# A change to a kernel

A Trainium2 kernel in raw Bass. Each change is traced through the code before it is run; then its result is given, and at the end why.

## The inputs

From the reference program:

~~~python
D_MODEL = 1024
BATCH = 1
SEQ = 256
DEPTH = 1
GRID_W = 64
CTX_LEN = 256
RMS_EPS = 1e-6
N_MOD = 6
NA_HEADS = 8
NA_HEAD_DIM = 64
NA_WIDTH = NA_HEADS * NA_HEAD_DIM
WIN_ROWS = 8
WIN_COLS = 16
NA_QCB = 16
NA_KCB = 32
HG_HEADS = 4
HG_DK = 128
HG_DV = 128
HG_KEY_WIDTH = HG_HEADS * HG_DK
HG_WIDTH = HG_HEADS * HG_DV
HG_CHUNK = 64
GQA_Q_HEADS = 8
GQA_KV_HEADS = 2
GQA_HEAD_DIM = 64
GQA_Q_WIDTH = GQA_Q_HEADS * GQA_HEAD_DIM
GQA_KV_WIDTH = GQA_KV_HEADS * GQA_HEAD_DIM
GQA_BLOCK = 128
ROPE_THETA = 10000.0
N_BRANCHES = 3
BRANCH_W = 512
N_GROUPS = 4
EXPERTS_PER_GROUP = 4
N_EXPERTS = N_GROUPS * EXPERTS_PER_GROUP
TOP_K = 2
EXPERT_HIDDEN = 512
IN_SPLITS = (NA_WIDTH, NA_WIDTH, NA_WIDTH,
             HG_KEY_WIDTH, HG_KEY_WIDTH, HG_KEY_WIDTH, HG_WIDTH, HG_WIDTH,
             GQA_Q_WIDTH, GQA_KV_WIDTH, GQA_KV_WIDTH,
             D_MODEL, D_MODEL, D_MODEL)
kernel_name = 'hybrid_na_hgrn2_gqa_hmoe_dit'
_drawn_inputs = setup_inputs
def setup_inputs(seed: int = 0) -> dict:
    key = jax.random.key(seed)
    ks = iter(jax.random.split(key, 32))
    d = D_MODEL
    def nrm(shape, s):
        return jax.random.normal(next(ks), shape, jnp.float32) * s
    return {
        'x': nrm((BATCH, SEQ, d), 1.0),
        'c': nrm((BATCH, d), 1.0),
        'ctx': nrm((BATCH, CTX_LEN, d), 1.0),
        'c_ctx': nrm((d,), 1.0),
        'w_ada': nrm((DEPTH, d, N_MOD * d), 0.5 * d ** -0.5),
        'b_ada': nrm((DEPTH, N_MOD * d), 0.02),
        'g_mix': 1.0 + nrm((DEPTH, d), 0.1),
        'g_ffn': 1.0 + nrm((DEPTH, d), 0.1),
        'w_in': nrm((DEPTH, d, IN_COLS), d ** -0.5),
        'na_rpb': nrm((DEPTH, NA_HEADS, 2 * WIN_ROWS - 1, 2 * WIN_COLS - 1), 0.1),
        'hg_lb_logits': nrm((DEPTH, 2, HG_KEY_WIDTH), 1.0),
        'hg_norm_g': 1.0 + nrm((DEPTH, HG_DV), 0.1),
        'gqa_qnorm_g': 1.0 + nrm((DEPTH, GQA_HEAD_DIM), 0.1),
        'gqa_knorm_g': 1.0 + nrm((DEPTH, GQA_HEAD_DIM), 0.1),
        'w_branch': nrm((DEPTH, N_BRANCHES, BRANCH_W, d), BRANCH_W ** -0.5),
        'w_out': nrm((DEPTH, d, d), d ** -0.5),
        'w_group_router': nrm((DEPTH, d, N_GROUPS), d ** -0.5),
        'b_group_router': nrm((DEPTH, N_GROUPS), 0.01),
        'w_expert_router': nrm((DEPTH, d, N_EXPERTS), d ** -0.5),
        'b_expert_router': nrm((DEPTH, N_EXPERTS), 0.01),
        'w_exp_gate': nrm((DEPTH, N_EXPERTS, d, EXPERT_HIDDEN), d ** -0.5),
        'w_exp_up': nrm((DEPTH, N_EXPERTS, d, EXPERT_HIDDEN), d ** -0.5),
        'w_exp_down': nrm((DEPTH, N_EXPERTS, EXPERT_HIDDEN, d), EXPERT_HIDDEN ** -0.5),
        'g_final': 1.0 + nrm((d,), 0.1),
    }
def setup_inputs(seed=0):
    import zlib
    import numpy as np
    out = dict(_drawn_inputs(seed))
    spreads = {}
    factors = {'b_ada': 3.642,
     'g_mix': 2.972,
     'na_rpb': 8.0,
     'hg_norm_g': 4.031,
     'gqa_qnorm_g': 8.0,
     'gqa_knorm_g': 8.0,
     'b_group_router': 53.874,
     'b_expert_router': 64.0,
     'g_ffn': 4.481}
    for name, (base, spread) in spreads.items():
        noise = np.random.default_rng([zlib.crc32(name.encode()), seed]).standard_normal(out[name].shape)
        drawn = base * np.exp(spread * noise) if base else spread * noise
        out[name] = jnp.asarray(drawn.astype(out[name].dtype))
    for name, factor in factors.items():
        out[name] = (out[name] * factor).astype(out[name].dtype)
    return out
~~~

## The kernel

This version passes the check below. Parts that the changes do not touch are left out, as marked.

~~~python
import numpy as np
import concourse.bass as bass
from concourse import mybir
from concourse.alu_op_type import AluOpType as ALU
from contextlib import ExitStack
F32 = mybir.dt.float32
I32 = mybir.dt.int32
I8 = mybir.dt.int8
ACT = mybir.ActivationFunctionType
AX = mybir.AxisListType
P = 128
D = 1024
KD = D // P
L = 256
NT = L // P
GRID = 64
ROWS = L // GRID
WR, WC = 8, 16
HD = 64
NH = 8
HGH = 4
NE = 16
NG = 4
EPG = NE // NG
EH = 512
KH = EH // P
BW = NH * HD
CAP = 64
PAIRS = NE // 2
MAXPASS = L // CAP
EPS = 1e-6
QSCALE = HD ** -0.5
NEG = -1e30
RB = ROWS + 2
ROUTES = NG + NE
FRONT = ["ff", "fb", "hq", "hg", "hi", "nk", "nq", "nv", "gq", "gkv"]
# ... lines 37 to 47 stand in the diff
MIX_K = KD // MIXES
def taken(n):
# ... lines 50 to 60 left out
FILLS = [f for g in FRONT if g[:3] != "out" for f in group_fills(g)]
FILLS += [(f"out{i}", t, "dve") for t in range(NT) for i in range(2)]
PBANKS = 3
WARM = (7, 4, 1, 3)
BANK_OF = [7 if f[:2] == ("ff", 3) else n % PBANKS for n, f in enumerate(FILLS)]
ROW_GROUPS = (4, 5, 10, 11)
POOLED = (6, 7, 8, 9, 4, 5, 10, 11)
# ... lines 68 to 76 left out
UNITS = [(k, t, c) for k in ("na", "gq") for t in range(NT) for c in range(4)]
# ... lines 78 to 88 left out
def ada_in_step(i):
    return [POOLED[i]] if 0 <= i < LOOP_SUMS else []
# ... lines 91 to 95 left out
def shared_no(name, i=0):
    return SHARED.index((name, i))
# ... lines 98 to 104 stand in the diff
        shared = banks[3:5]
        score = banks[5:7]
        pv_bank = banks[7]
        route_bank = (banks[7], banks[6])
        def at(start, *dims):
            n = int(np.prod(dims))
            v = sb[:, start:start + n]
            if len(dims) == 2:
                v = v.rearrange("p (a b) -> p a b", b=dims[1])
            if len(dims) == 3:
                v = v.rearrange("p (a b c) -> p a b c", b=dims[1], c=dims[2])
            return v
        slot = [at(i * SLOT, SLOT) for i in range(9)]
# ... lines 118 to 142 left out
        C0 = F0 + 8192
# ... lines 144 to 147 left out
        x_nat = at(C0 + 2048, NT, D)
# ... lines 149 to 156 left out
        h_sb = at(C0, KD, P)
        g_last = at(C0 + 4096, D)
        he = at(C0 + 5120, EH)
        sl = at(C0 + 5632, EH)
        heT = at(C0 + 6656, KH, P)
        y_sb = at(C0 + 7168, D)
        S0 = at(C0 + 7168, 8, P)
        row2 = at(C0 + 7168, D)
        bT = at(C0 + 8192, 4, L)
        na_q = at(C0 + 9216, 4, L)
        aT = na_q
        slot.append(at(C0 + 8192, SLOT))
        gq = at(C0 + 10240, NT, 512)
        gqT = at(C0 + 11264, 4, L)
# ... lines 171 to 178 stand in the diff
        def keep(n, *dims):
            v = at(pos[0], *dims) if dims else at(pos[0], n)
            pos[0] += n
            assert pos[0] <= TOTAL, pos[0]
            return v
        small = keep(SMALL)
        def sm(name):
# ... lines 186 to 191 stand in the diff
        lower, span = keep(8), keep(8)
# ... lines 193 to 200 stand in the diff
        zeros = at(C0 + 512, 256)
        ones_now = at(C0 + 768, P)
        r_all = keep(2 * ROUTES, NT, ROUTES)
        r_gm, r_gs, r_sm = keep(2), keep(2), keep(2)
        r_m1, r_m2, r_w1, r_w2, r_d = keep(2), keep(2), keep(2), keep(2), keep(2)
        r_shift, r_const = keep(KD * ROUTES, KD, ROUTES), keep(ROUTES)
        x1_part, x1_bias = keep(4), keep(2)
        r_t, r_sel, r_eg = keep(8, NT, NG), keep(8, NT, NG), keep(8, NT, NG)
        r_em, r_et = keep(32, NT, NE), keep(32, NT, NE)
        oh1, oh2 = keep(32, NT, NE), keep(32, NT, NE)
        member, comb, posm = keep(32, NT, NE), keep(32, NT, NE), keep(32, NT, NE)
        count, over = keep(1), keep(3)
# ... lines 213 to 227 stand in the diff
        masks = ctx.enter_context(nc.sbuf_tensor("masks", [P, LEVELS - 1, P], I8))
        passes = ctx.enter_context(nc.sbuf_tensor("passes", [1, 1], I32))
        def sem(name):
            return ctx.enter_context(nc.semaphore(name))
# ... lines 232 to 238 left out
        w_in_ = [sem(f"weights_in{i}") for i in range(SLOTS)]
        w_used = sem("weights_used")
        ada_in, ada_part_used, ada_summed = [sem("ada_in0"), sem("ada_in1")], sem("ada_part_used"), sem("ada_summed")
# ... lines 242 to 252 left out
        g_sum, g_root, g_rec, gqa_ready = sem("g_sum"), sem("g_root"), sem("g_rec"), sem("gqa_ready")
# ... lines 254 to 259 left out
        x1_ready, x1_sum, x1_root, xn_ready = sem("x1_ready"), sem("x1_sum"), sem("x1_root"), sem("xn_ready")
        x1_bias_ready, x1_rec = sem("x1_bias_ready"), sem("x1_rec")
        xT_ready = sem("xT_ready")
# ... lines 263 to 266 left out
        choice_ready = sem("choice_ready")
        token_of_ready, token_sum, token_rows_ready = sem("token_of_ready"), sem("token_sum"), sem("token_rows_ready")
# ... lines 269 to 276 stand in the diff
        he_ready, turned, heT_ready = sem("he_ready"), sem("hidden_turned"), sem("heT_ready")
        down_ready, y_out = sem("down_ready"), sem("y_out")
# ... lines 279 to 287 left out
            eng.wait_ge(out_by[who], count_)
        def ada_place(g):
# ... lines 290 to 295 stand in the diff
            return v[:, :, :, 0, :].rearrange("p s b m -> p b s m")
        @block.sync
        def _(sp):
# ... lines 299 to 324 stand in the diff
                sp.dma_start(ada_mix[g].rearrange("p a b -> p (a b)"), d["ada_mix"][g, :, :]).then_inc(mix_in[g], 16)
                cols = slice(1024 * g, 1024 * g + 1024)
                sp.dma_start(slot[0][:, cols], d["front_w"][0, :, cols]).then_inc(ff_in[g], 16)
# ... lines 328 to 330 left out
            for n, name in enumerate(FRONT):
                if name == "ff":
                    continue
                if earlier(n):
# ... lines 335 to 344 stand in the diff
                if name == "hq":
# ... lines 346 to 351 left out
                if name in PARTS_AFTER:
                    for q in range(PARTS * PARTS_AFTER.index(name), PARTS * PARTS_AFTER.index(name) + PARTS):
                        if q > 1:
                            sp.wait_ge(ada_part_used, q - 1)
                        sp.dma_start(ada_part[q % 2], d["ada_w"][q, :, :]).then_inc(ada_in[q % 2], 16)
                if name == "gate2":
                    sp.wait_ge(b_ready, 1)
                    sp.dma_start(b_rows, d["b_rows"][:, 0:2, :]).then_inc(brow_in, 16)
                    sp.dma_start(row5.rearrange("p (a b) -> p a b", a=2), d["b_rows"][:, 2:4, :]).then_inc(row5_in, 16)
# ... lines 361 to 383 stand in the diff
                with sp.Fori(1, n_pass) as p:
                    with sp.Fori(0, PAIRS) as j:
# ... lines 386 to 392 stand in the diff
                    sp.wait_ge(fin_by["act" if i == 0 else "dve"], t + 1)
                    sp.dma_start(d["out"][t * P:t * P + P, cols], normed[:, t, cols]).then_inc(stored, 16)
            sp.wait_ge(stored, 16 * 2 * NT)
        @block.gpsimd
        def _(pool):
# ... lines 398 to 406 left out
                pool.tensor_tensor(c_, sm("cos"), gn, ALU.mult)
# ... lines 408 to 410 left out
            for q in range(PARTS * len(POOLED)):
# ... lines 412 to 426 left out
                if q % PARTS == PARTS - 1:
                    pool.sem_inc(ada_summed, 1)
# ... lines 429 to 450 left out
            pool.tensor_tensor(kx, kx, gk, ALU.mult).then_inc(gqa_ready, 1)
# ... lines 452 to 457 left out
            pool.wait_ge(up_ready, LAST)
            pool.wait_ge(y_stored, 16 * LAST)
            for q in range(2 * NT):
                pool.dma_start(y_back[:, q, :], d["y_rows"][q * P:q * P + P, :]).then_inc(y_in[q], 16)
            pool.nop()
        @block.scalar
        def _(act):
            act.dma_start(cvec, d["cvec"]).then_inc(c_in, 16)
            act.dma_start(small[:, 0:SMALL_FIRST], d["small_w"][:, 0:SMALL_FIRST]).then_inc(first_in, 16)
            for k in range(0, KD, 2):
                act.wait_ge(x_in[k // 2], 16)
                act.activation(sq[:, k, :], hT[:, k, :], ACT.Square).then_inc(sq_by["act"], 1)
# ... lines 470 to 475 left out
            act.activation(rstd_row, pv_bank[:, :], ACT.Sqrt, bias=sm("eps"), scale=1.0 / D).then_inc(rms_root, 1)
            for g in range(MIXES):
# ... lines 478 to 480 left out
                act.activation(ada_rows[:, g % 2, :], score[g % 2][:, :], ACT.Copy).then_inc(mix_out, 1)
            act.wait_ge(lb_in, 1)
            act.activation(lb_e, lb_e, ACT.Exp).then_inc(lb_ready, 1)
            def fill(n):
# ... lines 485 to 496 left out
                elif name == "hi":
                    act.activation(v_hg[:, i, :], ps[:, :], ACT.Copy).then_inc(done, 1)
                elif name == "nk":
                    act.activation(na_k[:, i, :], ps[:, :], ACT.Copy).then_inc(done, 1)
                elif name == "nq":
                    act.activation(na_q[:, 2 * i:2 * i + 2, :], two, ACT.Copy, scale=QSCALE).then_inc(done, 1)
                elif name == "nv":
                    if i == 0:
                        act.wait_ge(silu_hg, 2)
                    act.activation(na_v[:, i, :], ps[:, :], ACT.Copy).then_inc(done, 1)
                elif name == "gq":
                    act.activation(gq[:, i, :], ps[:, :], ACT.Copy).then_inc(done, 1)
                elif name == "gkv":
                    act.activation(gkv[:, 2 * i:2 * i + 2, :], two, ACT.Copy).then_inc(done, 1)
                elif name[:4] == "gate":
# ... lines 512 to 514 left out
                    act.activation(gates[:, c:c + 2, :], two, ACT.Copy).then_inc(done, 1)
            def level_keys(v):
# ... lines 517 to 519 left out
                act.activation(dst, two_halves(A0 + 7168, 3 * HALF, m, HALF), ACT.Copy).then_inc(k_level_ready, 1)
# ... lines 521 to 530 left out
            act.activation(o_tmp, o_sb, ACT.Square).then_inc(o_sq, 1)
            fill(fill_no("nv", 3))
            for i in range(2):
                act.wait_ge(shared_ready, shared_no("osq", i) + 1)
                act.activation(o_tmp[:, 2 * i:2 * i + 2, :],
                               shared[shared_no("osq", i) % 2][:, :].rearrange("p (a b) -> p a b", a=2),
                               ACT.Sqrt, bias=sm("eps"), scale=1.0 / P).then_inc(shared_out, 1)
            for i in range(STEPS):
                for e in range(2):
# ... lines 540 to 542 left out
                    act.activation(probs[:, e, :], score[e][:, :], ACT.Exp, bias=nmax[:, 2 * i + e:2 * i + e + 1],
                                   accum_out=sums[:, 2 * i + e:2 * i + e + 1]).then_inc(exp_ready, 1)
                for n in FILLER_AT[i]:
                    fill(n)
                if i == G_STEP:
                    act.wait_ge(g_sum, 1)
                    act.activation(g_ms, g_ms, ACT.Sqrt, bias=sm("eps"), scale=1.0 / HD).then_inc(g_root, 1)
# ... lines 550 to 553 left out
            act.activation(stat[:, 4:5], sm("eps"), ACT.Sqrt)
            for t in range(NT):
                for i in range(2):
                    u = 2 * t + i
                    cols = slice(512 * i, 512 * i + 512)
                    if u == 3:
                        act.wait_ge(xT_ready, 3)
# ... lines 561 to 567 stand in the diff
                        act.activation(x1_bias[:, t:t + 1], x1_part[:, u:u + 1], ACT.Identity, bias=sm("eps"),
                                       scale=1.0 / D).then_inc(x1_bias_ready, 1)
                act.wait_ge(x1_bias_ready, t + 1)
# ... lines 571 to 577 stand in the diff
            act.activation(r_eg, r_eg, ACT.Exp).then_inc(gexp_out, 1)
            act.wait_ge(gexp_in, 2)
            act.activation(r_d, r_d, ACT.Exp).then_inc(gexp_out, 1)
            def pair(n):
                act.wait_ge(gate_ready, n + 1)
                act.wait_ge(he_ready, n)
                act.activation(sl, banks[2][:, :], ACT.Silu).then_inc(silu_ready, 1)
                act.wait_ge(turned, n + 1)
                act.wait_ge(down_ready, 2 * n)
                act.activation(heT, banks[6][:, :].rearrange("p (a b) -> p a b", b=P), ACT.Copy).then_inc(heT_ready, 1)
            for n in range(PAIRS):
                pair(n)
            act.wait_ge(passes_ready, 2)
# ... lines 591 to 597 stand in the diff
                    with act.Fori(0, PAIRS) as j:
                        pair(p * PAIRS + j)
                act.wait_ge(later_passes, 1)
            act.activation(stat[:, 5:6], sm("eps"), ACT.Sqrt)
# ... lines 602 to 605 left out
            act.activation(fin_bias, fin_part[:, 0:NT], ACT.Identity, bias=sm("eps"), scale=1.0 / D)\
               .then_inc(fin_bias_ready, 1)
            for t in range(NT):
# ... lines 609 to 612 left out
                act.activation(stat[:, 2 + t:3 + t], fin_part[:, NT + t:NT + t + 1], ACT.Sqrt, bias=fin_bias[:, t:t + 1],
                               scale=1.0 / D).then_inc(fin_root, 1)
# ... lines 615 to 620 left out
        def _(pe):
            def take_slot(n):
                pe.wait_ge(w_in_[SLOT_OF[n]], 16 * len([m for m in earlier(n) + [n] if m]))
# ... lines 624 to 718 left out
            def outputs():
                pe.wait_ge(xy_ready, LEVELS + 2)
                pe.wait_ge(shared_out, shared_no("lev8", 1) + 1)
                for i in range(2):
                    ps = take_shared(shared_no("o", i))
                    for hh in range(2):
                        h = 2 * i + hh
                        for t in range(NT):
                            o = ps[:, hh * L + t * P:hh * L + (t + 1) * P]
                            cols = slice(h * P, (h + 1) * P)
# ... lines 729 to 740 left out
            def turn_gqa():
                pe.wait_ge(gqa_ready, 1)
# ... lines 743 to 753 left out
            def ada_turn(g):
                pe.wait_ge(ada_summed, POOLED.index(g) + 1)
# ... lines 756 to 763 left out
            def scores(i):
                kind, t, c = UNITS[i]
# ... lines 766 to 779 left out
            def values(i):
                kind, t, c = UNITS[i]
# ... lines 782 to 890 left out
            def turn_tokens(t, h):
                pe.wait_ge(x1_ready, 2 * t + h + 1)
# ... lines 893 to 899 left out
                ins.then_inc(xT_ready, 1)
# ... lines 901 to 927 left out
            for i, g in enumerate(POOLED[LOOP_SUMS:]):
                pe.wait_ge(ada_summed, LOOP_SUMS + i + 1)
                pe.matmul(banks[4 + i][:, :], ones, ada_sum[g], start=True, stop=True).then_inc(row5_ready, 1)
# ... lines 931 to 937 left out
            pe.wait_ge(xn_ready, NT)
            def gather(n, S, halves=range(2)):
                if 0 in halves:
                    pe.wait_ge(cut_ready, n + 1)
                    pe.wait_ge(h_out, 2 * n)
# ... lines 943 to 949 stand in the diff
                pe.wait_ge(token_of_ready, 1)
                if n:
                    pe.wait_ge(token_rows_ready, 2 * n)
                for t in range(NT):
# ... lines 954 to 1004 stand in the diff
                for t in range(NT):
                    ins = pe.transpose(banks[7][:, t * P:(t + 1) * P], SW_now[:, t, :], ident)
                ins.then_inc(turn_ready, 1)
            def scatter(n, halves=range(2)):
                pe.wait_ge(cutT_ready, n - (LAST - 1))
                for i in halves:
                    pe.wait_ge(y_out, 2 * n + (i + 1))
                    for t in range(NT):
                        pe.matmul(banks[(0, 1, 7, 2)[2 * i + t]][:, :], ST_now[:, t, :], y_sb[:, i * 512:(i + 1) * 512],
# ... lines 1014 to 1021 stand in the diff
                    gather(n + 1, S_now[(n + 1) % 2], (0,))
                if n == LAST:
                    turn_weighted(n)
                turn_hidden(n)
                if n < LAST:
                    gather(n + 1, S_now[(n + 1) % 2], (1,))
# ... lines 1028 to 1035 stand in the diff
            with pe.If(n_pass > 1):
                with pe.Fori(1, n_pass) as p:
                    with pe.Fori(0, PAIRS) as j:
                        n = p * PAIRS + j
# ... lines 1040 to 1052 stand in the diff
        def _(dve):
            steps = [0]
# ... lines 1055 to 1068 left out
            def add_ada(g):
# ... lines 1070 to 1077 left out
                else:
                    parts, dst = ps[:, :].rearrange("p (c q) -> p c q", c=4), mod[:, 4 * g:4 * g + 4, 0]
                    dve.tensor_reduce(dst, parts, AX.X, ALU.add).then_inc(shared_out, 1)
            b_ada = sm("b_ada")
            dve.wait_ge(first_in, 16)
            for g in range(MIXES):
# ... lines 1084 to 1086 left out
                parts = shared_wait(shared_no("mix", g))[:, :].rearrange("p (c q s) -> p c s q", c=4, q=4)[:, :, 0:2, :]
# ... lines 1088 to 1199 left out
            def o_reciprocal(i):
                dve.wait_ge(shared_out, shared_no("osq", i) + 1)
                half = o_tmp[:, 2 * i:2 * i + 2, :]
                dve.reciprocal(half, half).then_inc(o_rec, 1)
# ... lines 1204 to 1212 left out
            def gqa_squares():
# ... lines 1214 to 1218 left out
                dve.tensor_reduce(g_ms, g_sq.rearrange("p (a b) -> p a b", b=HD), AX.X, ALU.add).then_inc(g_sum, 1)
# ... lines 1220 to 1223 left out
            def maxima(i):
                kind, t, c = UNITS[i]
# ... lines 1226 to 1268 left out
            dve.wait_ge(shared_out, shared_no("ada", POOLED[LOOP_SUMS - 1]) + 1)
# ... lines 1270 to 1277 left out
            dve_out = out_by["dve"]
            for n in range(fill_no("br0"), fill_no("out0")):
# ... lines 1280 to 1286 left out
                if b == 0:
                    dve.tensor_tensor(y, ps, g, ALU.mult).then_inc(dve_out, 1)
                else:
                    link(dve.tensor_tensor(g, ps, g, ALU.mult))
                    dve.wait_ge(dve_out, 4 * (b - 1) + i + 1)
                    dve.tensor_tensor(y, y, g, ALU.add).then_inc(dve_out, 1)
            dve.wait_ge(shift_sum, 1)
            link(dve.tensor_reduce(r_const, pv_bank[:, 64:64 + KD * ROUTES].rearrange("p (k n) -> p n k", k=KD), AX.X, ALU.add))
            dve.tensor_tensor(r_const, r_const, sm("router_b"), ALU.add).then_inc(const_ready, 1)
            dve.wait_ge(xnat_in, 16)
            def residual(n):
# ... lines 1298 to 1326 stand in the diff
            logits(0)
# ... lines 1328 to 1398 left out
            def modulate(n):
                dve.wait_ge(up_ready, n)
                for i in range(2):
                    dve.wait_ge(gather_ready, 2 * n + (i + 1))
                    for c in range(4):
                        k = 4 * i + c
                        ins = dve.tensor_scalar(h_sb[:, k, :], banks[i][:, c * P:(c + 1) * P], A_ffn[:, k:k + 1],
                                                mod[:, 3 * KD + k, 0:1], ALU.mult, ALU.add)
                    ins.then_inc(h_out, 1)
            def gated(n):
                dve.wait_ge(silu_ready, n + 1)
                dve.wait_ge(up_ready, n + 1)
                dve.wait_ge(turned, n)
                dve.tensor_tensor(he, sl, banks[3][:, :], ALU.mult).then_inc(he_ready, 1)
            def turned_out(n):
                dve.wait_ge(turn_ready, n - (LAST - 1))
# ... lines 1415 to 1426 stand in the diff
                dve.wait_ge(token_sum, n + 1)
                for e in range(2):
                    part = slice(e * CAP, (e + 1) * CAP)
                    dve.tensor_scalar(token_rows[part, n:n + 1], banks[7][part, 384 + 2 * n + e:385 + 2 * n + e], 1024.0, None,
                                      ALU.add).then_inc(token_rows_ready, 1)
            def experts_out(n, halves=range(2)):
                if isinstance(n, int):
                    dve.wait_ge(y_stored, 16 * n)
                for i in halves:
                    dve.wait_ge(down_ready, 2 * n + (i + 1))
                    cols = slice(512 * i, 512 * i + 512)
                    dve.tensor_tensor(y_sb[:, cols], banks[4 + i][:, :], row5[:, cols], ALU.mult).then_inc(y_out, 1)
            def gathered_back(rows):
                for q in rows:
                    dve.wait_ge(y_in[q], 16)
# ... lines 1442 to 1449 stand in the diff
            modulate(0)
# ... lines 1451 to 1456 left out
            for i in range(2):
                dve.wait_ge(row5_ready, i + 1)
                part = row5[:, 512 * i:512 * i + 512]
                dve.tensor_tensor(part, part, banks[4 + i][:, :], ALU.add).then_inc(row5_out, 1)
            dve.wait_ge(row5_out, 2)
            gated(0)
            for n in range(1, LAST + 1):
# ... lines 1464 to 1467 left out
                if n + 1 < PAIRS:
                    select(S_now[(n + 1) % 2], n + 1)
                else:
# ... lines 1471 to 1476 stand in the diff
            experts_out(LAST, (0,))
            gathered_back((2 * NT - 1,))
            scattered(LAST, (0,))
# ... lines 1480 to 1482 left out
            experts_out(LAST, (1,))
            scattered(LAST, (1,))
            with dve.If(n_pass > 1):
                with dve.Fori(1, n_pass) as p:
                    dve.drain()
                    dve.tensor_scalar(posm, posm, -float(CAP), None, ALU.add)
                    dve.drain()
# ... lines 1490 to 1498 left out
                dve.drain()
                dve.sem_inc(later_passes, 1)
                scaled_tokens()
                dve.drain()
            dve.drain()
            dve.sem_inc(xg_ready, NT)
            for t in range(NT):
# ... lines 1506 to 1512 stand in the diff
for _name, *_dims in (("ident", P), ("eps", 1), ("b_ada", 48), ("g_mix", KD),
                      ("ones", P), ("upto", P), ("iota", CAP), ("limits", MAXPASS - 1),
                      ("rank", NE), ("first_slot", NE), ("token", NT), ("g_ffn", KD), ("lb", 8), ("hg_g", 1),
                      ("gqn", HD), ("gqn_swapped", HD), ("gkn", HD), ("gkn_swapped", HD),
                      ("router_b", ROUTES), ("router", KD, 32), ("cos", NT, HD), ("sin", NT, HD)):
    SM[_name] = (SMALL, _dims)
    SMALL += int(np.prod(_dims))
SMALL_FIRST = SM["ones"][0]
def columns(v):
    return v.reshape(-1, P).T
def shape_constants():
# ... lines 1524 to 1527 left out
    pos = np.stack([t // GRID, t % GRID], axis=-1).astype(f)
# ... lines 1529 to 1531 left out
    cos = np.concatenate([np.cos(ang)] * 2, axis=-1).reshape(NT, P, HD).transpose(1, 0, 2)
# ... lines 1533 to 1556 left out
    for half in range(2):
# ... lines 1558 to 1568 left out
def kernel(**inputs):
# ... lines 1570 to 1583 left out
    gate = weight_slots(part["gate"])
# ... lines 1585 to 1620 left out
    arrays = {
# ... lines 1622 to 1630 left out
        "g_last": np.tile(a["g_final"], (P, 1)),
# ... lines 1632 to 1640 left out
~~~

## The check

Each version is built for the chip and then run in the instruction-level simulator with its race detector on. The run must end, and the outputs must be finite and agree with the reference within bounds. A version can fail by a data race, a semaphore race, a deadlock, NaN or inf, wrong values, a read of memory that it has not written, or a refusal by the build. The simulator fills memory that was never written with NaN and refuses most reads of bytes that still belong to an earlier tile.

## Change 1, to the kernel above

~~~diff
--- before.py
+++ after.py
@@ -37,11 +37,13 @@
 FRONT += [f"gate{i}" for i in range(6)]
 FRONT += ["br0", "br1", "br2", "out0", "out1"]
 FSLOTS = 3
-SLOTS = 10
+SLOTS = 11
 SLOT = 4096
-RING = ((3, 4), (5, 6), (7, 0), (8, 9), (1, 2))
+RING = (3, 4, 5, 6, 7, 0, 9, 8, 1, 2, 10)
+PASS_SLOTS = ((3, 4), (5, 6), (1, 2))
 LAST = PAIRS - 1
 STORED = LAST * P
+HALVES = 6 * PAIRS
 SLOT_OF = [n % FSLOTS for n in range(len(FRONT))]
 USES = [len([n for n in range(1, len(FRONT)) if SLOT_OF[n] == s]) for s in range(FSLOTS)]
 MIXES = 4
@@ -98,7 +100,7 @@
 def build(nc, d):
     ctx = ExitStack()
     with ctx:
-        TOTAL = 55557
+        TOTAL = 56327
         sb = ctx.enter_context(nc.sbuf_tensor("sb", [P, TOTAL], F32))
         banks = [ctx.enter_context(nc.psum_tensor(f"bank{i}", [P, 512], F32)) for i in range(8)]
         proj = banks[0:3]
@@ -171,8 +173,9 @@
         cT = gqT
         gkT = at(C0 + 12288, 512)
         S_now = [at(C0 + 12288 + 256 * i, NT, P) for i in range(2)]
-        normed, xg, sq_out = at(2 * SLOT, NT, D), at(2 * SLOT + 2048, NT, 512), (at(2 * SLOT + 3072, 1024), slot[8][:, 0:1024])
-        y_back = at(SLOT, 2 * NT, D)
+        normed, xg, sq_out = at(0, NT, D), at(2048, NT, 512), (at(3072, 1024), slot[9][:, 2048:3072])
+        y_back = at(7 * SLOT, 2 * NT, D)
+        acc = at(C0 + 8192, NT, D)
         E0 = C0 + 12800
         consts = {}
         pos = [E0]
@@ -186,6 +189,10 @@
             o, dims = SM[name]
             return small[:, o:o + int(np.prod(dims))] if len(dims) == 1 else at(E0 + o, *dims)
         ident, ones, slots_iota = sm("ident"), sm("ones"), sm("iota")
+        qcos, qsin = keep(128, NT, HD), keep(128, NT, HD)
+        kcos, ksin = keep(128, NT, HD), keep(128, NT, HD)
+        keep(SLOT // 2 - 6 * NT * HD)
+        tail_half = at(E0 + SM["cos"][0], SLOT // 2)
         cvec = keep(KD * 32, KD, 32)
         mod = keep(96, 48, 2)
         A_mix, A_ffn = keep(16, KD, 2), keep(8)
@@ -193,8 +200,6 @@
         lb_e, lb_p = keep(8), keep(8)
         warm = keep(1)
         g_ms = keep(24)
-        qcos, qsin = keep(128, NT, HD), keep(128, NT, HD)
-        kcos, ksin = keep(128, NT, HD), keep(128, NT, HD)
         nmax = keep(32)
         sums = keep(32)
         stat = keep(8)
@@ -213,15 +218,18 @@
         passes_f = keep(1)
         slot_of, slot_ok = keep(32, NT, NE), keep(4)
         slot_at, slot_w = keep(4), keep(4)
-        xn = keep(NT * D, NT, D)
-        SW_now, ST_now = keep(NT * P, NT, P), keep(NT * P, NT, P)
+        SW_now, ST_now = at(C0 + 6144, NT, P), at(C0 + 6144 + NT * P, NT, P)
+        x1_inv = keep(2)
+        spare = keep(NT * D, NT, D)
         xT = [[at(C0 + 6144, 4, P), at(C0 + 6656, 4, P)],
-              [at(C0 + 12288, 4, P), sb[:, pos[0] - 2 * NT * P:pos[0]].rearrange("p (a b) -> p a b", b=P)]]
-        ada_part = [xn[:, i, :] for i in range(2)]
+              [at(C0 + 12288, 4, P), at(C0 + 5120, 4, P)]]
+        ada_part = [spare[:, i, :] for i in range(2)]
         ada_sum = {g: at(F0 + 4096 + 512 * i, 512) for i, g in enumerate(ROW_GROUPS)}
         ada_sum.update({10: at(C0, 512), 11: at(C0 + 512, 512)})
         ada_sum.update({6: at(C0 + 11264, 512), 7: at(C0 + 11776, 512), 8: at(C0 + 12288, 512),
-                        9: sb[:, pos[0] - 2 * NT * P:pos[0]]})
+                        9: tail_half[:, 768:1280]})
+        half = [[s[:, 0:2048], s[:, 2048:4096]] for s in slot]
+        half.append([spare.rearrange("p t d -> p (t d)"), tail_half])
         fin_part, fin_bias = keep(4), keep(2)
         token_rows = ctx.enter_context(nc.sbuf_tensor("token_rows", [P, LAST], I32))
         token_of = keep(NT * NE, NT, NE)
@@ -269,8 +277,7 @@
         rows_cleared = sem("rows_cleared")
         cut_ready = sem("cut_for_gather")
         weighted, turn_ready, cutT_ready = sem("weighted_slots"), sem("slots_turned"), sem("cut_for_scatter")
-        w_in_late = [sem(f"weights_in_late{i}") for i in range(SLOTS)]
-        half_used = sem("half_used")
+        first_blocks_used, half_used = sem("first_blocks_used"), sem("half_used")
         y_stored, y_in = sem("y_stored"), [sem(f"y_in{i}") for i in range(2 * NT)]
         gather_ready, h_out = sem("gather_ready"), sem("h_out")
         gate_ready, up_ready, silu_ready = sem("gate_ready"), sem("up_ready"), sem("silu_ready")
@@ -290,6 +297,11 @@
             return ada_sum[g]
         def slot_value(s):
             return 16 * USES[s] if s < FSLOTS else 0
+        def pieces(q):
+            return 2 if q == len(RING) else 1
+        def landed(q):
+            r = q % len(RING)
+            return slot_value(RING[r]) + 16 * sum(2 * pieces(o) for o in range(r, q + 1, len(RING)))
         def two_halves(start, apart, m, n):
             v = sb[:, start:start + 2 * (m + apart)].rearrange("p (s x) -> p s x", s=2)
             v = v[:, :, 0:n].rearrange("p s (b two m) -> p s b two m", two=2, m=m)
@@ -299,26 +311,23 @@
             def load(s, row):
                 sp.dma_start(slot[s], d["expert_w"][bass.ds(row, 1), :, :].rearrange("a p n -> p (a n)")
                              if not isinstance(row, int) else d["expert_w"][row, :, :]).then_inc(w_in_[s], 16)
-            def load_half(s, row, h):
-                cols = slice(2048 * h, 2048 * h + 2048)
-                sp.dma_start(slot[s][:, cols], d["expert_w"][row, :, cols]).then_inc((w_in_, w_in_late)[h][s], 16)
-            def wait_half_used(m, h):
-                n, kind = m // 3, m % 3
+            def load_half(q, e, blocks=range(4)):
+                n, kind, h = q // 6, q // 2 % 3, q % 2
+                s = RING[q % len(RING)]
+                a, b = 512 * blocks[0], 512 * (blocks[-1] + 1)
+                sp.dma_start(half[s][e][:, a:b], d["expert_w"][6 * n + 3 * e + kind, :, 2048 * h + a:2048 * h + b])\
+                  .then_inc(w_in_[s], 16)
+            def wait_half_used(q):
+                n, kind, h = q // 6, q // 2 % 3, q % 2
                 if kind == 2:
                     sp.wait_ge(down_ready, 2 * n + h + 1)
                 elif h == 0:
                     sp.wait_ge(half_used, 2 * n + kind + 1)
                 else:
                     sp.wait_ge((gate_ready, up_ready)[kind], n + 1)
-            def load_pair(m):
-                for h in range(2):
-                    if m >= 5:
-                        wait_half_used(m - 5, h)
-                    for e in range(2):
-                        load_half(RING[m % 5][e], m // 3 * 6 + 3 * e + m % 3, h)
-            def load_both(s, row):
-                load_half(s, row, 0)
-                load_half(s, row, 1)
+            def load_both(q):
+                for e in range(2):
+                    load_half(q, e)
             for i in range(4):
                 sp.dma_start(hT[:, 2 * i:2 * i + 2, :], d["xcT"][:, 2 * i:2 * i + 2, :]).then_inc(x_in[i], 16)
             for g in range(MIXES):
@@ -335,10 +344,12 @@
                     sp.wait_ge(w_used, taken(earlier(n)[-1]))
                 if name == "gate5":
                     sp.wait_ge(pv_out, 2)
-                    load_both(3, 0)
-                    load_half(4, 3, 0)
+                    load_both(0)
+                    load_half(1, 0)
                     sp.wait_ge(shared_out, shared_no("ada", POOLED[LOOP_SUMS - 1]) + 1)
-                    load_half(7, 2, 0)
+                    load_half(4, 0)
+                    sp.wait_ge(gqa_ready, 1)
+                    load_half(10, 1)
                 cols = SLOT // 2 if name == "gkv" else SLOT
                 s = SLOT_OF[n]
                 sp.dma_start(slot[s][:, 0:cols], d["front_w"][n, :, 0:cols]).then_inc(w_in_[s], 16)
@@ -361,23 +372,35 @@
                     sp.dma_start(x_nat, d["x_nat"]).then_inc(xnat_in, 16)
             sp.wait_ge(shared_out, shared_no("pT", 2 * STEPS - 1) + 1)
             sp.wait_ge(pv_out, 4)
-            load_half(4, 3, 1)
+            load_half(1, 1)
             sp.wait_ge(w_used, taken(FRONT.index("gate5")))
-            load_pair(1)
+            load_both(2)
+            load_both(3)
             sp.wait_ge(shared_out, shared_no("ada", POOLED[LOOP_SUMS - 1]) + 1)
             sp.wait_ge(out_by["dve"], 4)
-            load_half(7, 2, 1)
+            load_half(4, 1)
             sp.wait_ge(w_used, taken(FRONT.index("br2")))
-            load_both(0, 5)
-            load_both(9, 9)
+            load_both(5)
+            load_both(6)
             sp.wait_ge(out_by["dve"], 12)
-            load_both(8, 6)
+            load_both(7)
             sp.wait_ge(w_used, taken(FRONT.index("out0")))
-            load_both(1, 7)
+            load_both(8)
             sp.wait_ge(w_used, taken(FRONT.index("out1")))
-            load_both(2, 10)
-            for m in range(5, 3 * PAIRS):
-                load_pair(m)
+            load_both(9)
+            sp.wait_ge(ada_summed, len(POOLED))
+            sp.wait_ge(x1_sum, 2 * NT)
+            load_half(10, 0)
+            for p in range(2):
+                if p == 0:
+                    sp.wait_ge(first_blocks_used, 1)
+                else:
+                    wait_half_used(0)
+                for e in range(2):
+                    load_half(len(RING), e, range(2 * p, 2 * p + 2))
+            for q in range(len(RING) + 1, HALVES):
+                wait_half_used(q - len(RING))
+                load_both(q)
             sp.wait_ge(passes_ready, 2)
             n_pass = sp.value_load(passes[0:1, 0:1], min_val=1, max_val=MAXPASS)
             with sp.If(n_pass > 1):
@@ -386,7 +409,7 @@
                         sp.wait_ge(down_ready, (p * PAIRS + j) * 2)
                         for m in range(3):
                             for e in range(2):
-                                load(RING[m][e], j * 6 + (3 * e + m))
+                                load(PASS_SLOTS[m][e], j * 6 + (3 * e + m))
             for i in (1, 0):
                 for t in range(NT):
                     cols = slice(512 * i, 512 * i + 512)
@@ -561,7 +584,7 @@
                         act.activation(xT[1][0].rearrange("p a b -> p (a b)"), shared[0][:, :], ACT.Copy)\
                            .then_inc(xT_out["act"], 1)
                     act.wait_ge(x1_ready, u + 1)
-                    act.activation(xn[:, t, cols], x_nat[:, t, cols], ACT.Square, accum_out=x1_part[:, u:u + 1])\
+                    act.activation(spare[:, t, cols], x_nat[:, t, cols], ACT.Square, accum_out=x1_part[:, u:u + 1])\
                        .then_inc(x1_sum, 1)
                     act.wait_ge(x1_sum, u + 1)
                     if i == 0:
@@ -571,7 +594,8 @@
                 act.activation(stat[:, t:t + 1], x1_part[:, u:u + 1], ACT.Sqrt, bias=x1_bias[:, t:t + 1],
                                scale=1.0 / D).then_inc(x1_root, 1)
             act.wait_ge(x1_rec, NT)
-            act.activation(xn[:, 1, :], x_nat[:, 1, :], ACT.Copy, scale=stat[:, 1:2]).then_inc(xn_ready, 1)
+            act.wait_ge(xT_ready, 2 * NT)
+            act.activation(x_nat[:, 1, :], x_nat[:, 1, :], ACT.Copy, scale=x1_inv[:, 1:2]).then_inc(xn_ready, 1)
             act.wait_ge(router_ready, NT)
             act.dma_start(g_last, d["g_last"]).then_inc(glast_in, 16)
             act.wait_ge(gexp_in, 1)
@@ -591,7 +615,7 @@
             n_pass = act.value_load(passes[0:1, 0:1], min_val=1, max_val=MAXPASS)
             def squares(t, i):
                 u = 2 * i + t
-                return act.activation(sq_out[i][:, 512 * t:512 * t + 512], x_nat[:, t, 512 * i:512 * i + 512], ACT.Square,
+                return act.activation(sq_out[i][:, 512 * t:512 * t + 512], acc[:, t, 512 * i:512 * i + 512], ACT.Square,
                                       accum_out=fin_part[:, u:u + 1])
             with act.If(n_pass > 1):
                 with act.Fori(1, n_pass) as p:
@@ -943,7 +967,7 @@
                 for i in halves:
                     for c in range(4):
                         for t in range(NT):
-                            ins = pe.matmul(banks[i][:, c * P:(c + 1) * P], xn[:, t, (4 * i + c) * P:(4 * i + c + 1) * P],
+                            ins = pe.matmul(banks[i][:, c * P:(c + 1) * P], x_nat[:, t, (4 * i + c) * P:(4 * i + c + 1) * P],
                                             S[:, t, :], start=(t == 0), stop=(t == NT - 1))
                     ins.then_inc(gather_ready, 1)
             def tokens_of_slots(n, S):
@@ -954,51 +978,52 @@
                     ins = pe.matmul(banks[7][:, 384 + 2 * n:386 + 2 * n], S[:, t, :], token_of[:, t, 2 * n:2 * n + 2],
                                     start=(t == 0), stop=(t == NT - 1))
                 ins.then_inc(token_sum, 1)
-            def take_half(m, h):
-                for s in RING[m % 5]:
-                    if h == 0:
-                        pe.wait_ge(w_in_[s], slot_value(s) + 16 * (m // 5 + 1))
-                    else:
-                        pe.wait_ge(w_in_late[s], 16 * (m // 5 + 1))
-            def retake(r, n):
-                for s in RING[r]:
-                    pe.wait_ge(w_in_[s], slot_value(s) + 16 * (5 - LAST) + n * 16)
+            def ring(q):
+                return lambda k, e: half[RING[(q + k // 4) % len(RING)]][e][:, k % 4 * 512:k % 4 * 512 + 512]
+            def whole(m, o=0):
+                return lambda k, e: slot[PASS_SLOTS[m][e]][:, o + k * 512:o + (k + 1) * 512]
+            def take_half(q):
+                pe.wait_ge(w_in_[RING[q % len(RING)]], landed(q))
+            def retake(m, n):
+                for s in PASS_SLOTS[m]:
+                    q = [o for o in range(HALVES) if RING[o % len(RING)] == s][-1]
+                    pe.wait_ge(w_in_[s], landed(q) - 16 * LAST + n * 16)
             def stay_warm(n):
                 for _ in range(n):
                     pe.matmul(banks[1][:, :], ident, small[:, 0:512], start=True, stop=True)
-            def two_experts(bank, pair_, parts, lhsT, o=0, m=None, n=None):
+            def two_experts(bank, weights_at, parts, lhsT, q=None, n=None):
                 for k in range(parts):
-                    if m is not None and k % 4 == 0:
-                        if m == 3 * LAST + 1:
+                    if q is not None and k % 4 == 0:
+                        if q == 6 * LAST + 2:
                             stay_warm(1)
-                        take_half(m, k // 4)
+                        take_half(q + k // 4)
                     if n is not None and k % 4 == 0:
                         pe.wait_ge(h_out, 2 * n + (k // 4 + 1))
                     for e in range(2):
-                        ins = pe.matmul(bank[e * CAP:(e + 1) * CAP, :], lhsT[:, k, e * CAP:(e + 1) * CAP],
-                                        slot[pair_[e]][:, o + k * 512:o + (k + 1) * 512],
+                        ins = pe.matmul(bank[e * CAP:(e + 1) * CAP, :], lhsT[:, k, e * CAP:(e + 1) * CAP], weights_at(k, e),
                                         start=(k == 0), stop=(k == parts - 1))
-                    if m is not None and k == 3:
+                    if q == 0 and k == 1:
+                        ins.then_inc(first_blocks_used, 1)
+                    if q is not None and parts == KD and k == 3:
                         ins.then_inc(half_used, 1)
                 return ins
-            def gate(n, pair_, m=None):
+            def gate(n, weights_at, q=None):
                 pe.wait_ge(silu_ready, n)
-                two_experts(banks[2], pair_, KD, h_sb, m=m, n=n).then_inc(gate_ready, 1)
-            def up(n, pair_, m=None):
+                two_experts(banks[2], weights_at, KD, h_sb, q=q, n=n).then_inc(gate_ready, 1)
+            def up(n, weights_at, q=None):
                 pe.wait_ge(he_ready, n)
-                two_experts(banks[3], pair_, KD, h_sb, m=m).then_inc(up_ready, 1)
+                two_experts(banks[3], weights_at, KD, h_sb, q=q).then_inc(up_ready, 1)
             def turn_hidden(n):
                 pe.wait_ge(he_ready, n + 1)
                 pe.wait_ge(heT_ready, n)
                 for k in range(KH):
                     ins = pe.transpose(banks[6][:, k * P:(k + 1) * P], he[:, k * P:(k + 1) * P], ident)
                 ins.then_inc(turned, 1)
-            def down(n, pair_, halves=range(2)):
-                if 0 in halves:
+            def down(n, i, weights_at, q=None):
+                if i == 0:
                     pe.wait_ge(heT_ready, n + 1)
                     pe.wait_ge(y_out, 2 * n)
-                for i in halves:
-                    two_experts(banks[4 + i], pair_, KH, heT, 2048 * i).then_inc(down_ready, 1)
+                two_experts(banks[4 + i], weights_at, KH, heT, q=q).then_inc(down_ready, 1)
             def turn_weighted(n):
                 pe.wait_ge(weighted, n - (LAST - 1))
                 pe.wait_ge(cutT_ready, n - LAST)
@@ -1014,8 +1039,8 @@
                                   start=True, stop=True).then_inc(scat_ready, 1)
             gather(0, S_now[0])
             for n in range(PAIRS):
-                gate(n, RING[3 * n % 5], 3 * n)
-                up(n, RING[(3 * n + 1) % 5], 3 * n + 1)
+                gate(n, ring(6 * n), 6 * n)
+                up(n, ring(6 * n + 2), 6 * n + 2)
                 if n < LAST:
                     tokens_of_slots(n, S_now[n % 2])
                 if n < LAST:
@@ -1028,8 +1053,7 @@
                 for i in range(2):
                     if n == LAST and i == 0:
                         stay_warm(2)
-                    take_half(3 * n + 2, i)
-                    down(n, RING[(3 * n + 2) % 5], (i,))
+                    down(n, i, ring(6 * n + 4 + i), 6 * n + 4 + i)
                     if n == LAST:
                         scatter(n, (i,))
             n_pass = pe.value_load(passes[0:1, 0:1], min_val=1, max_val=MAXPASS)
@@ -1040,13 +1064,14 @@
                         pe.wait_ge(scat_out, (n - LAST) * 4)
                         gather(n, S_now[0])
                         retake(0, n)
-                        gate(n, RING[0])
+                        gate(n, whole(0))
                         retake(1, n)
-                        up(n, RING[1])
+                        up(n, whole(1))
                         turn_weighted(n)
                         turn_hidden(n)
                         retake(2, n)
-                        down(n, RING[2])
+                        for i in range(2):
+                            down(n, i, whole(2, 2048 * i))
                         scatter(n)
             pe.nop()
         @block.vector
@@ -1298,29 +1323,29 @@
                 i, t = int(FILLS[n][0][3]), FILLS[n][1]
                 cols = slice(512 * i, 512 * i + 512)
                 dve.wait_ge(fill_ready, n + 1)
-                dve.tensor_tensor(xn[:, t, cols], banks[BANK_OF[n]][:, :], row2[:, cols], ALU.mult).then_inc(dve_out, 1)
+                dve.tensor_tensor(spare[:, t, cols], banks[BANK_OF[n]][:, :], row2[:, cols], ALU.mult).then_inc(dve_out, 1)
                 dve.wait_ge(dve_out, emptied(n)[1])
-                dve.tensor_tensor(x_nat[:, t, cols], x_nat[:, t, cols], xn[:, t, cols], ALU.add).then_inc(x1_ready, 1)
+                dve.tensor_tensor(x_nat[:, t, cols], x_nat[:, t, cols], spare[:, t, cols], ALU.add).then_inc(x1_ready, 1)
             def tokens_out(t, h):
                 dve.wait_ge(xT_ready, 2 * t + h + 1)
                 dve.tensor_copy(xT[t][h].rearrange("p a b -> p (a b)"), shared[h][:, :]).then_inc(xT_out["dve"], 1)
             def rstd(t):
                 dve.wait_ge(x1_root, t + 1)
-                dve.reciprocal(stat[:, t:t + 1], stat[:, t:t + 1]).then_inc(x1_rec, 1)
+                dve.reciprocal(x1_inv[:, t:t + 1], stat[:, t:t + 1]).then_inc(x1_rec, 1)
                 dve.wait_ge(x1_rec, t + 1)
             def logits(t):
                 dve.wait_ge(router_ready, t + 1)
                 return dve.scalar_tensor_tensor(out=r_all[:, t, :], in0=route_bank[t][:, 0:ROUTES],
-                                                scalar=stat[:, t:t + 1], in1=r_const, op0=ALU.mult, op1=ALU.add)
+                                                scalar=x1_inv[:, t:t + 1], in1=r_const, op0=ALU.mult, op1=ALU.add)
             first_out = fill_no("out0")
             residual(first_out)
             residual(first_out + 1)
             rstd(0)
-            dve.tensor_scalar(xn[:, 0, :], x_nat[:, 0, :], stat[:, 0:1], None, ALU.mult).then_inc(xn_ready, 1)
             residual(first_out + 2)
             tokens_out(0, 0)
             tokens_out(0, 1)
             residual(first_out + 3)
+            dve.tensor_scalar(x_nat[:, 0, :], x_nat[:, 0, :], x1_inv[:, 0:1], None, ALU.mult).then_inc(xn_ready, 1)
             tokens_out(1, 1)
             rstd(1)
             dve.wait_ge(const_ready, 1)
@@ -1415,12 +1440,12 @@
                 dve.tensor_copy(ST_now, banks[7][:, 0:NT * P].rearrange("p (t c) -> p t c", t=NT)).then_inc(cutT_ready, 1)
             def scaled_tokens():
                 for t in range(NT):
-                    ins = dve.tensor_tensor(xg[:, t, :], x_nat[:, t, 0:512], g_last[:, 0:512], ALU.mult)
+                    ins = dve.tensor_tensor(xg[:, t, :], acc[:, t, 0:512], g_last[:, 0:512], ALU.mult)
             def scattered(n, halves=range(2)):
                 for i in halves:
                     for t in range(NT):
                         dve.wait_ge(scat_ready, 4 * (n - LAST) + (2 * i + t + 1))
-                        y = x_nat[:, t, 512 * i:512 * i + 512]
+                        y = acc[:, t, 512 * i:512 * i + 512]
                         ins = dve.tensor_tensor(y, y, banks[(0, 1, 7, 2)[2 * i + t]][:, :], ALU.add)
                         ins.then_inc(scat_out, 1)
             def rows_of_tokens(n):
@@ -1442,8 +1467,8 @@
                     if q >= NT:
                         dve.drain()
                     t = q % NT
-                    dve.scalar_tensor_tensor(out=x_nat[:, t, :], in0=y_back[:, q, :], scalar=slot_w[:, q:q + 1],
-                                             in1=x_nat[:, t, :], op0=ALU.mult, op1=ALU.add)
+                    dve.scalar_tensor_tensor(out=acc[:, t, :], in0=y_back[:, q, :], scalar=slot_w[:, q:q + 1],
+                                             in1=acc[:, t, :], op0=ALU.mult, op1=ALU.add)
                 dve.drain()
             select(S_now[1], 1)
             weights()
@@ -1471,6 +1496,8 @@
                     weigh(S_now[n % 2], n, n)
                 experts_out(n - 1)
             n_pass = dve.value_load(passes[0:1, 0:1], min_val=1, max_val=MAXPASS)
+            for t in range(NT):
+                dve.tensor_scalar(acc[:, t, :], x_nat[:, t, :], stat[:, t:t + 1], None, ALU.mult)
             gated(LAST)
             turned_out(LAST)
             gathered_back(range(2 * NT - 1))
@@ -1506,7 +1533,7 @@
                 dve.wait_ge(fin_root, t + 1)
                 dve.reciprocal(stat[:, 2 + t:3 + t], stat[:, 2 + t:3 + t]).then_inc(fin_rec, 1)
                 dve.wait_ge(fin_rec, t + 1)
-                dve.scalar_tensor_tensor(out=normed[:, t, 512:1024], in0=x_nat[:, t, 512:1024], scalar=stat[:, 2 + t:3 + t],
+                dve.scalar_tensor_tensor(out=normed[:, t, 512:1024], in0=acc[:, t, 512:1024], scalar=stat[:, 2 + t:3 + t],
                                          in1=g_last[:, 512:1024], op0=ALU.mult, op1=ALU.mult).then_inc(fin_by["dve"], 1)
 SM = {}
 SMALL = 0
~~~

### Trace

1. The diff, in order.
- Constants: `SLOTS` 10 to 11, `RING` becomes eleven single slots, `PASS_SLOTS` and `HALVES = 48` are new.
- `TOTAL` goes from 55557 to 56327 words.
- `normed, xg, sq_out[0]` move to slot 0, `sq_out[1]` to slot 9's second half, `y_back` to slot 7; `acc` is new in slot 9's first half.
- `qcos..ksin` move behind `small`, followed by 1280 spare words; `tail_half` covers both.
- `SW_now, ST_now` and `xT[1][1]` move into C0; `xn` becomes `spare`; `x1_inv` is new.
- Semaphores: `w_in_late` goes, `first_blocks_used` comes.
- SP loads, PE `take_half`/`retake`/`two_experts`, ACT squares and scale, and DVE `rstd`, in-place scale and `acc` follow these.

2. Space. Growth in `keep` is 1280 + 2 - 512 = 770, exactly the growth of `TOTAL`. In bytes, 56327 x 4 = 225308 of 229376, of which some is reserved. `token_rows` takes 28 and `passes` 4. `masks` takes 128(LEVELS-1), and `LEVELS` is not printed.

3. Does `tail_half` start and end where it should? `cos` and `sin` are the last entries of `SM`, 128 words each; with the four 128-word tables that is 768, and 768 + 1280 = 2048. `ada_sum[9]` at 768:1280 lies in the padding. `stay_warm` reads `small[:, 0:512]`, far before `cos`. The load into it follows `wait_ge(gqa_ready, 1)` (the last Pool product) and the last in-loop ada sum, so the readers of the tables and group 9 are done.

4. Can that `gqa_ready` wait stall SP for ever? Pool computes it after its whole ada loop, so every ada part must be loaded before gate5. `PARTS_AFTER` and `FILLER_AT` are left out; nothing printed shows a part or a needed fill after gate5.

5. Ring counts. q=0 goes to slot 3 with two DMAs, `landed(0)` = 32. q=11 sends two blocks for two experts, four DMAs, so `landed(11)` = 32 + 64 = 96, matching `pieces(11) == 2`. Slot 10: q=10 loads e=1 early and e=0 late, 32 in all. Slots 0 to 2 add `slot_value`. A slot's next loads start only after PE passed its wait for the previous ones, so one semaphore per slot is unambiguous.

6. Reuse waits. q=12 waits for q=1: `gate_ready >= 1`. q=13 waits for q=2: `half_used >= 2`, raised by up 0 at k=3. q=47 waits for q=36 (n=6, kind 0, h 0): `half_used >= 13`, raised by gate 6. `first_blocks_used` rises at k=1 of q=0 only, on a different instruction from k=3. For down, `parts == KH`, so the k=3 instruction gets only `down_ready`. Matmuls complete in order, as the Trainium skill's TensorE page states, so the last increment covers both experts.

7. Early loads versus older tenants. Slots 3, 4, 7, 5, 6, 0, 9, 8, 1, 2 are filled behind the same waits as before. `spare` (q=10, e=0) follows `ada_summed` 8 and `x1_sum` 4; the residual's reads precede `x1_ready`, which precede ACT's squares. Closed.

8. The passes. `retake` asks for `landed(q) - 112 + 16n`; at n=8 that is one load more than landed. `PASS_SLOTS` are slots 1 to 6, while `y_back`, `acc` and `normed` sit in 7, 9 and 0. No collision.

9. Late tenants. Slot 9 last holds q=39 (pair 6, up, half 1), released by `up_ready` 7, which `modulate(7)` waited for before `acc` is written. Slot 7 last holds q=37, pair 6's gate; Pool waits `up_ready` 7. Slot 0 last holds q=38, also pair 6's up.

10. In-place `x_nat`. For t=0, DVE has waited `x1_root` 1 (ACT squares read) and, via `tokens_out(0, 1)`, `xT_ready` 2 (PE transposes read). For t=1, ACT waits `x1_rec` 2 and `xT_ready` 4. Gather waits `xn_ready` NT. `stat` keeps the root and `x1_inv` the reciprocal, so `acc = x_nat * stat` restores x1. `xT[1][1]` shares `he`'s bytes, but `gated(0)` follows PE's gate, after the router reads. Values hold.

11. Who orders the writes of `acc` with their first reader? After the loop DVE runs `dve.tensor_scalar(acc[:, t, :], ...)` for t=0 and 1, with no `then_inc`, no `link` and no drain. Next come `gated(LAST)`, `turned_out(LAST)` and `gathered_back(range(2 * NT - 1))`. In the last, q=0 waits `y_in[0]`, skips the drain because `if q >= NT` is false, and reads and rewrites `acc[:, 0, :]`; q=1 does so for row 1.

12. Does some wait in between cover it indirectly? `gated` waits `silu_ready` 8, `up_ready` 8 and `turned` 7, none of which depends on a DVE increment after `acc`. Its own `he_ready` feeds `turn_hidden(LAST)`, but `turned_out` waits `turn_ready`, raised by `turn_weighted(LAST)`, which PE issues before `turn_hidden`. `y_in` comes from Pool, gated by `up_ready` 7 and `y_stored`. No chain leads from the `acc` writes to q=0.

13. Is DVE queue order enough? The Trainium skill's VectorE page says a same-engine read-after-write is not made safe by the DRAIN, though one intervening operation removed the measured staleness. Two or more intervene here, so on silicon the value is probably right. An ordering argument needs a semaphore or drain, however. The kernel supplies them even across distance: `dve.wait_ge(dve_out, 4 * (b - 1) + i + 1)` bridges several operations, and q=2 drains for q=0's write. The old accumulator was ordered much earlier through ACT and PE; the new one is not.

14. Weighing. Ring counts, reuse and aliasing close; step 4 stays a mild doubt. The unsynchronised `acc` write and read in step 11 occurs on every schedule, and a detector that orders accesses only by semaphores and drains would report it as a data race. The doubt is whether it accepts DVE queue order with operations between. The forecast is a data race on `acc`.

Verdict before the run: it fails with a data race (chance of passing: 42 in 100).

### Result

The version failed with a data race.

~~~text
RaceCondition: Single-core race (core 0)
READ(sb) without proper synchronization with prior op WRITE(sb) which is DVE instruction #488, but this READ is only synchronized with DVE instructions through #487.
Prior Instruction I-4444 : DVE TensorScalarPtr out=[dt.float32@sb_set+45056:[[56327, 128], [1, 1024]]] in=[dt.float32@sb_set+38912:[[56327, 128], [1, 1024]], dt.float32@sb_set+53300:[[56327, 128], [1, 1]]] op0=AluOpType.mult reverse0=False op1=AluOpType.bypass reverse1=False apply_transpose=False is_tensor_scalar_addr=False is_scalar_tensor_tensor=False is_tensor_tensor_scan=False negate_second_output=False 
Current Instruction I-4453 : DVE TensorScalarPtr wait:S[y_in0]>=16 out=[dt.float32@sb_set+45056:[[56327, 128], [1, 1024]]] in=[dt.float32@sb_set+28672:[[56327, 128], [1, 1024]], dt.float32@sb_set+53843:[[56327, 128], [1, 1]], dt.float32@sb_set+45056:[[56327, 128], [1, 1024]]] op0=AluOpType.mult reverse0=False op1=AluOpType.add reverse1=False apply_transpose=False is_tensor_scalar_addr=False is_scalar_tensor_tensor=True is_tensor_tensor_scan=False negate_second_output=False 
~~~

## Trying a fix

Step 11 found it. The write, DVE #488 at `sb+45056`, is row 0 of `acc`; its input at 38912 is `x_nat`. The read waiting `y_in0` is q=0 of `gathered_back`, covered only through #487. Draining after both `acc` rows supplies the missing order for q=0 and q=1.

~~~diff
--- before.py
+++ after.py
@@ -1499,4 +1499,5 @@
             for t in range(NT):
                 dve.tensor_scalar(acc[:, t, :], x_nat[:, t, :], stat[:, t:t + 1], None, ALU.mult)
+            dve.drain()
             gated(LAST)
             turned_out(LAST)
~~~

The drain stands after both writes of `acc` and before `gated(LAST)`, so the read-modify-writes at q=0 and q=1 are ordered; q=2 and q=3 already drain. It waits only for earlier DVE work, changes no semaphore count and takes no space, so it adds no deadlock. The remaining risk is a hidden fault in the moved tail buffers, but the late tenants of slots 0, 7 and 9 check out against `up_ready`. A pass is likely. Chance of passing: 87 in 100.

The patched version passed the check.

The run confirms that the drain after both `acc` writes closes the race and that the check finds no second fault behind it; the patched version was not run on a chip. It is a cure that undoes no line of the change. One drain serves q=0 and q=1, and q=2 and q=3 have their own.

## Why change 1 failed

The rule comes from the message: a read must be synchronized with the prior write to the same bytes even when both are DVE instructions; queue order is not enough, even with other DVE operations between them.

Before the change the accumulator was `x_nat`, whose writes were ordered by `x1_ready`, ACT's `x1_sum` and DVE's wait on `x1_root`.

On a chip, harm is unlikely: the Trainium skill's VectorE page reports that one intervening DVE operation removed the measured staleness, and several intervene here.

The trace in hindsight. The forecast before the first run was right. Step 11 decided it by naming the `acc` write and the q=0 read, step 12 closed the indirect chains, and both hold. Steps 13 and 14 held the doubt whether queue order satisfies the detector; the message settles that it does not. Step 4 rested on the left-out `PARTS_AFTER` and `FILLER_AT`, step 2 on the unprinted `LEVELS`, and step 9 on the unprinted call of `modulate(7)`. The patched version keeps every edit of the change, so the doubts on space, the `gqa_ready` stall and the ring are settled for the check, not for a chip.

To carry over. When a change adds a write whose bytes the same engine reads later, as with this freshly written accumulator, look for a semaphore wait or a drain that orders the read after the write, and run a conditional drain's test by hand for the first trips.
